# A change to a kernel

A Trainium2 kernel in raw Bass. Each change is traced through the code before it is run; then its result is given, and at the end why.

## The inputs

From the reference program:

~~~python
D_MODEL = 1024
BATCH = 1
SEQ = 1024
DEPTH = 2
DEC_BATCH = 8
DEC_SEQ = 4
PAST_LEN = 4096
PAGE_SIZE = 128
N_MIXERS = 2
N_ATTN_LAYERS = (DEPTH + 1) // 2
N_MLSTM_LAYERS = DEPTH // 2
N_META = 16
EPS = 1e-6
ATT_HEADS = 16
ATT_KV_HEADS = 4
ATT_GROUP = ATT_HEADS // ATT_KV_HEADS
ATT_HEAD_DIM = D_MODEL // ATT_HEADS
WINDOW = 128
ATT_BLOCK = 128
NUM_BUCKETS = 32
MAX_DISTANCE = 128
ML_HEADS = 4
ML_DK = (D_MODEL // 2) // ML_HEADS
ML_DV = D_MODEL // ML_HEADS
ML_CHUNK = 64
GATE_SOFTCAP = 15.0
D_FF = 4 * D_MODEL
kernel_name = "hybrid_swa_sink_mlstm_decoder_step"
~~~

The reference program's inputs, by name, type and shape:

~~~text
x_prompt: float32 [1, 1024, 1024]
x_sample: float32 [8, 4, 1024]
cache_k: float32 [1, 8, 128, 4, 64]
cache_v: float32 [1, 8, 128, 4, 64]
state_C: float32 [1, 8, 4, 128, 256]
state_n: float32 [1, 8, 4, 128]
state_m: float32 [1, 8, 4]
meta_tokens: float32 [16, 1024]
rel_table: float32 [32, 16]
norm_mix: float32 [2, 1024]
norm_mlp: float32 [2, 1024]
attn_w_qkv: float32 [1, 1024, 1536]
attn_q_norm: float32 [1, 64]
attn_k_norm: float32 [1, 64]
attn_sinks: float32 [1, 16]
attn_w_o: float32 [1, 1024, 1024]
mlstm_w_in: float32 [1, 1024, 3072]
mlstm_w_gate: float32 [1, 1024, 8]
mlstm_b_gate: float32 [1, 8]
mlstm_out_norm: float32 [1, 1024]
mlstm_w_out: float32 [1, 1024, 1024]
mlp_w_up: float32 [2, 1024, 4096]
mlp_w_down: float32 [2, 4096, 1024]
~~~

## The kernel

This version passes the check below. Parts that the changes do not touch are left out, as marked.

~~~python
from contextlib import ExitStack
import numpy as np
import concourse.bass as bass
from concourse import mybir
F32 = mybir.dt.float32
F32R = mybir.dt.float32r
ACT = mybir.ActivationFunctionType
ALU = mybir.AluOpType
AX = mybir.AxisListType.X
P = 128
D = 1024
KC = D // P
SEQ, META, NB, NS = 1024, 16, 8, 4
SAMPLE = NB * NS
BLK = 128
NBLK = SEQ // BLK
COL_S = SEQ
COL_M = SEQ + SAMPLE
T = SEQ + SAMPLE + META
TG = 358
TP = 3 * TG
TG1 = COL_M // 3
# ... lines 23 to 26 left out
MH, DK, DV = 4, 128, 256
VH = DV + 1
# ... lines 29 to 36 left out
U_IN = U_MLP0 + 8
U_OUT = U_IN + 24
# ... lines 39 to 45 left out
def outs_through(u):
    if u < U_MLP0:
        return u + 1
    if u < U_IN:
        return N_MLP0 + 2 * (u - U_MLP0) - 6
    if u < U_OUT:
        return N_IN + 1 + (u - U_IN) + 1
# ... lines 53 to 55 left out
def is_down(u):
    return U_MLP0 + 4 <= u < U_IN or U_MLP1 + 4 <= u < U_END
# ... lines 58 to 83 left out
def shape_constants():
    c = {}
    c["ident"] = np.eye(P, dtype=np.float32)
# ... lines 87 to 109 left out
def scan_constant():
    keep = np.ones((MH, TP), np.float32)
    keep[:, 0:SEQ:BLK] = 0.0
    keep[:, COL_S:COL_M:NS] = 0.0
    keep[:, COL_M] = 0.0
# ... lines 115 to 120 left out
CONST_COLS = CONST_AT["head_ones"][0]
CONST_ALL = _n
def build(nc, a, out, scratch):
    with ExitStack() as ctx:
# ... lines 125 to 132 left out
        BUF = 4320
        R5 = R4 + 2 * BUF + 1088
        R6 = R5 + BUF
        RC = R6 + BUF
# ... lines 137 to 139 left out
        def at(name, offset, shape, dt=F32):
            return nc.alloc_sbuf_tensor_at(name, shape, dt, offset=offset)
# ... lines 142 to 175 left out
        at_c = RC + (CONST_COLS * 4 + 31) // 32 * 32
        gains = at("gains", at_c, [P, 5, KC])
        qk_gain = at("qk_gain", at_c + 320, [P, 2])
        gain_rows = at("gain_rows", at_c + 352, [5 * KC, P])
        sinks = at("sinks", at_c + 160, [P, QH])
        nsinks = at("nsinks", at_c + 224, [P, QH])
        eps = at("eps", at_c + 288, [P, 1])
        tokout = [at(f"tokout{i}", at_c + 352 + i * 1024, [P, 256]) for i in range(2)]
        head_ones_r = at("head_ones_r", at_c + 352 + 1024, [P, P], F32R)
        gain_of = (0, 2, 1, 3)
        ident = cst[:, slice(*CONST_AT["ident"])]
        ones = cst[:, slice(*CONST_AT["ones"])]
        head_ones = at("head_ones", at_c + 352 + 512, [P, P])[:, :]
        ps = ctx.enter_context(nc.psum_tensor("ps", [P, 8, 512], F32))
        ssq = at("ssq", at_c + 352 + 2048 + 384 + 96 + KC * 2 * MH * 4, [P, TILES])
        def grp(ap):
            return ap.rearrange("p (g n) -> p g n", g=3)
        def grp1(ap):
            return ap[:, 0:COL_M].rearrange("p (g n) -> p g n", g=3)
# ... lines 195 to 210 left out
        x_saved, x1_saved = sem("x_saved"), sem("x1_saved")
# ... lines 212 to 282 left out
        def pe_unit(pe, u, n, hi, lo, sides=None, first_norm=None, side_at=(2, 4, 6), w=TG):
# ... lines 284 to 286 left out
            for k in range(KC):
                if first_norm is not None:
                    pe.wait_ge(norm_lo, part_base(first_norm) + k + 1)
                if sides and k in side_at:
                    sides(side_at.index(k))
# ... lines 292 to 300 left out
        def norm_cols(m):
            return slice(0, COL_M if m == 3 else TP)
# ... lines 303 to 361 left out
        small = [(head_ones, a["const"][:, CONST_COLS:CONST_ALL])]
        for half in range(2):
            small += [(qk_gain[HD * half:HD * half + HD, 0:1], a["attn_q_norm"].rearrange("a d -> d a")),
                      (qk_gain[HD * half:HD * half + HD, 1:2], a["attn_k_norm"].rearrange("a d -> d a"))]
        for s in range(4):
            gp, ip = divmod(s, 2)
            small += [(sinks[:, 4 * s:4 * s + 4].rearrange("p (a b) -> p a b", a=2),
# ... lines 369 to 378 left out
        def x_save(sp, c0, c1):
# ... lines 380 to 382 left out
            sp.dma_start(scratch["x0"][:, :, t], x[:, :, t]).then_inc(x_saved, 16)
# ... lines 384 to 389 left out
        def turn_x_pe(pe, c):
            x_tile_wait(pe, c)
            n = x_rows(c)
            for half in range(2):
# ... lines 394 to 396 left out
                for f in range(4):
                    last = nc.tensor.transpose(ps[:, turn_banks[c][half], f * P:f * P + n],
                                               tok(c)[:, (4 * half + f) * P:(4 * half + f + 1) * P], ident[0:n, 0:n])
# ... lines 400 to 421 left out
        def diag_pool(pool):
            for c in range(TILES):
# ... lines 424 to 433 left out
                nc.gpsimd.tensor_tensor(diag[0:n, c * P:c * P + n], ident[0:n, 0:n],
# ... lines 435 to 450 left out
        def first_group_pe(pe, u, g, sides=None, between=None):
# ... lines 452 to 454 left out
            for k in range(KC):
                if u == 0:
                    pe.wait_ge(norm_hi, KC * g + k + 1)
                if sides:
                    sides(k)
# ... lines 460 to 473 left out
        def gains_pe(pe):
            pe.wait_ge(gains_in, 48)
            nc.tensor.transpose(ps[:, 3, 0:5 * KC], gain_rows[:, :], ident[0:5 * KC, 0:5 * KC]
# ... lines 477 to 553 left out
        def first_units_dve(dve):
# ... lines 555 to 574 left out
            dve.wait_ge(const_in, 16 * len(small))
# ... lines 576 to 582 left out
            dve.wait_ge(x_saved, 32)
# ... lines 584 to 621 left out
        def side_bank(s):
            return 4 if s >= 3 * (V_LAST - 1) else 6 + s % 2
        def qkv_side_pe(pe, u, g):
# ... lines 625 to 630 left out
            if u >= V_UNITS:
                pe.wait_ge(head_lo, u - V_UNITS + 1)
                o = ps[:, side_bank(s), 0:TG]
# ... lines 634 to 636 left out
            else:
                pe.wait_ge(out_free, u + 1)
                src = vT
                for t in range(4 * g, min(4 * g + 4, TILES)):
                    n = x_rows(t)
                    last = nc.tensor.transpose(ps[0:n, side_bank(s), (t % 4) * P:(t % 4) * P + P],
                                               src[:, t * P:t * P + n], ident)
# ... lines 644 to 651 left out
        def qkv_side_act(act, u, groups=range(3)):
            for g in groups:
# ... lines 654 to 659 left out
                nc.scalar.activation(head_rstd[:, g, :], ps[:, side_bank(3 * u + g), 0:TG], ACT.Ln,
# ... lines 661 to 664 left out
        def qkv_act(act):
            for u in range(1, 12):
# ... lines 667 to 671 left out
                if u == V_UNITS:
                    act.wait_ge(const_in, 16 * len(small))
# ... lines 674 to 680 left out
        def qkv_side_dve(dve, u, groups=range(3)):
            for g in groups:
# ... lines 683 to 689 left out
                else:
                    dve.wait_ge(vt_ready, 3 * u + g + 1)
                    if u == 0 and g == 0:
                        dve.wait_ge(x_saved, 32)
                        dve.wait_ge(norm_hi, 3 * KC)
                    n, tiles = (P, 4) if g < 2 else (LAST, 1)
                    nc.vector.tensor_copy(
                        v_tok[0:n, 4 * g:4 * g + tiles, u * P:(u + 1) * P],
                        ps[0:n, side_bank(3 * u + g), :].rearrange("p (t n) -> p t n", t=4)[:, 0:tiles, :]
# ... lines 699 to 722 left out
        def turns_pe(pe, n):
            bank = 6 + n % 2
            if V_TURNS <= n < CACHE_TURNS:
                t0 = 2 * (n - V_TURNS)
                for i, t in enumerate(range(t0, min(t0 + 2, TILES))):
                    nr = x_rows(t)
                    nc.tensor.transpose(ps[0:nr, bank, 2 * BLK + P * i:2 * BLK + P * i + P], vT[:, t * P:t * P + nr],
                                        ident)
            elif CACHE_TURNS <= n < CACHE_TURNS + 2:
                t, nr = cache_src[n - CACHE_TURNS]
                for gp in range(2):
                    nc.tensor.transpose(ps[0:nr, bank, 2 * BLK + P * gp:2 * BLK + P * gp + P],
                                        kn[:, gp, t * P:t * P + nr], ident)
# ... lines 736 to 780 left out
        def line_write(sp):
            sp.wait_ge(line_c, 1)
            sp.dma_start(scratch["line"][:, 0:COPIES, :], line[:, :].unsqueeze(1).to_broadcast([QH, COPIES, LINE])
                         ).then_inc(line_out, 16)
        def bias_read(sp):
            sp.wait_ge(line_out, 16)
            sp.wait_ge(x_saved, 32)
# ... lines 788 to 801 left out
        at_s = at_c + 352 + 2048
# ... lines 803 to 819 left out
        def block_of(n):
            step, b = divmod(n, TILES)
            if b == 0:
                return (COL_M, META), (0, None, 0), BLK, BLK + META, step
            col = BLK * (b - 1)
            if b == 1:
                return (col, BLK), (COL_M, None, META), BLK - META, 2 * BLK, step
# ... lines 827 to 847 left out
        def att_transpose_pe(pe, n):
# ... lines 849 to 852 left out
            for k in range(4):
                bank = 4 + k // 2
                for part, (c0, nk) in enumerate(((k0, npk), (BLK, nq))):
                    if nk:
                        o = ps[0:nk, bank, (k % 2) * 2 * BLK + part * BLK:][:, 0:nq]
                        last = nc.tensor.transpose(o, prob_of(n, slice(0, nq), k, slice(c0, c0 + nk)),
                                                   ident[0:nq, 0:nq])
# ... lines 860 to 969 left out
        def att_scale_pool(pool, n):
# ... lines 971 to 974 left out
            nc.gpsimd.tensor_tensor(pr, pr, stat[0:nq, b3, 4, :].unsqueeze(2).to_broadcast([nq, 4, k1 - k0]),
# ... lines 976 to 1065 left out
        small += [(s_sink[64 * half:64 * half + 64, 0:1],
# ... lines 1067 to 1081 left out
        def spread_dve(dve):
# ... lines 1083 to 1087 left out
            for gp in range(2):
                for par in range(2):
# ... lines 1090 to 1092 left out
                    src = q[rows, 4 * gp:4 * gp + 4, COL_S:COL_M].rearrange("p c (b i) -> p b c i", i=NS)
                    nc.vector.tensor_copy(dst, src).then_inc(q_spread, 1)
        def turn_k_pe(pe, j):
# ... lines 1096 to 1100 left out
            for i in range(4):
                b = 4 * (j % 2) + i
                last = nc.tensor.transpose(ps[:, j % 2, P * i:P * i + P],
                                           k_raw[:, b, P * (j // 2):P * (j // 2) + P], ident)
# ... lines 1105 to 1113 left out
        def sample_bias_pool(pool):
# ... lines 1115 to 1117 left out
            nc.gpsimd.tensor_copy(sb_new[:, :, 0:WIN], s_bias[:, 0:WIN].unsqueeze(1).to_broadcast([P, 4, WIN])
# ... lines 1119 to 1125 left out
        def sample_scores_pe(pe):
# ... lines 1127 to 1129 left out
            for t in range(4):
                for c, ncol, keys in ((0, WIN, lambda gp, b: kcT[:, gp, b, :]),
                                      (WIN, SAMPLE, lambda gp, b: kn[:, gp, COL_S:COL_M])):
# ... lines 1133 to 1156 left out
        def sample_scale_dve(dve):
# ... lines 1158 to 1162 left out
            nc.vector.tensor_tensor(s_prob[:, :, :], s_prob[:, :, :],
                                    s_stat[:, 5, :].unsqueeze(2).to_broadcast([P, 4, SK]), ALU.mult
                                    ).then_inc(ss_dve, 1)
        def sample_turn_pe(pe):
            pe.wait_ge(ss_dve, 8)
            for t in range(4):
                nc.tensor.transpose(ps[:, 7, P * t:P * t + P], s_prob[:, t, 0:WIN], ident)
            for t in range(4):
                last = nc.tensor.transpose(ps[0:SAMPLE, 6, P * t:P * t + P], s_prob[:, t, WIN:SK], ident)
# ... lines 1172 to 1192 left out
        def sample_o(gp, par):
            rows = slice(HD * par, HD * par + HD)
            src = ps[rows, 6, 256 * gp:256 * gp + 256].rearrange("p (b h c i) -> p b h c i", b=NB, h=2, i=NS)
            hi, lo = (o[rows, 4 * gp:4 * gp + 4, COL_S:COL_M].rearrange("p c (b i) -> p b c i", i=NS)
# ... lines 1197 to 1270 left out
        def mlp_cols(layer):
            return (slice(0, T), TG, grp) if layer == 0 else (slice(0, COL_M), TG1, grp1)
        def half_cols(layer):
            return (T if layer == 0 else COL_M) // 2
# ... lines 1275 to 1785 left out
        stage = at("stage", R6, [P, TP])
        qk = at("qk", R3, [P, KC, TP])
        v = at("v", R0, [P, TILES, MH, VH])
# ... lines 1789 to 1800 left out
        sw_s = at("sw_s", R4 + 4096, [P, SAMPLE])
        cst_ = at("c_state", R4 + BUF, [P, MH, VH])
        n0_rows = at("n0_rows", R4 + 2048, [NB * MH, P])
        y_tok = at("y_tok", R2 + 2048, [P, MH, DV])
        y_g = at("y_g", R2 + 6144, [P, KC, P])
        qz = at("qz", R2 + 10240, [P, MH, NB, SAMPLE])
        y_s = at("y_s", R2 + 14336, [P, DV])
        y_gs = at("y_gs", R2 + 15360, [P, KC, SAMPLE])
        c0_a = at("c0_a", R2 + 21536, [P, 3, MH, VH])
        c0_b = at("c0_b", R0 + 2 * MH * VH * 4, [P, NB - 3, MH, VH])
        kb = [at(f"kb{i}", (at_c + 352 + 1152, R4 + 2 * BUF)[i], [P, 2, P], F32R) for i in range(2)]
        k_f = at("k_f", R0, [P, MH, P])
        v_f = at("v_f", R0 + 2048, [P, MH, VH])
        k_hl = at("k_hl", R0 + 32928, [P, MH, P], F32R)
        v_hl = at("v_hl", R0 + 28800, [P, MH, VH + 1], F32R)
        own_batch = at("own_batch", at_c + 3200, [P, NB])
        k_weight = at("k_weight", at_c + 3232, [P, 1])
        k_f_junk = at("k_f_junk", at_c + 3264, [P, NB])
        n_rows = at("n_rows", R0 + 34368 + 1024, [NB * MH + MH, P])
        n_cols = at("n_cols", R0 + 34368 + 1536, [P, NB * MH + MH])
        colv = at("colv", at_c + 352, [P, TILES, 2 * MH])
        mlast = at("mlast", at_c + 352 + 288, [P, MH])
        wk0 = at("wk0", at_c + 352 + 320, [P, MH])
        a_sb = at("a_sb", at_c + 352 + 352, [P, 2, MH])
        yst = at("yst", at_c + 352 + 384, [P, 5, MH])
# ... lines 1826 to 1832 stand in the diff
        bg15 = at("bg15", at_g + 32, [2 * MH, 1])
        causal = cst[:, slice(*CONST_AT["causal"])]
        own_causal = cst[:, slice(*CONST_AT["own_causal"])]
        small += [(bgate[:, :], a["mlstm_b_gate"].rearrange("l g -> g l")),
                  (wg_raw[:, :, :], a["mlstm_w_gate"][0].rearrange("(k p) n -> p k n", p=P))]
        wg_gained, f_moved = sem("wg_gained"), sem("f_moved")
        keep_in, gate_dve, gate_act = sem("keep_in"), sem("gate_dve"), sem("gate_act")
        vt2_ready, v2_taken, og_done, og_out = (sem(s) for s in
            ("vt2_ready", "v2_taken", "og_done", "og_out"))
        og_in = [sem(f"og_in{i}") for i in range(4)]
        o_sig = sem("o_sig")
        v_ones = sem("v_ones")
        cols_in, cols_ready, rows_out, mlast_in, wk0_ready = (sem(s) for s in (
            "cols_in", "cols_ready", "rows_out", "mlast_in", "wk0_ready"))
        bc_in = [sem("bc_in0"), sem("bc_in1")]
        (bc_free, kT_ready, st_ready, dm_ready, decay_ready, sw_ready, kts_ready, qs_ready, num_ready, dd_step,
         sq_ready, z_ready, ln_z, r_ready, ytok_ready, yT_ready, y_ready, yhi_ready, ylo_ready,
         cup_ready, c_new) = (sem(s) for s in (
             "bc_free", "kT_ready", "st_ready", "dm_ready", "decay_ready", "sw_ready", "kts_ready", "qs_ready",
             "num_ready", "dd_step", "sq_ready", "z_ready", "ln_z", "r_ready", "ytok_ready", "yT_ready", "y_ready",
             "yhi_ready", "ylo_ready", "cup_ready", "c_new"))
        (s_in, s_mm, s_masked, s_decay, s_prep, s_n0, qz_ready, c0_in, s_num, s_sq, s_max, s_z, s_ln, s_r, s_y,
         s_turned, s_gated, s_hi, s_lo) = (sem(s) for s in (
             "s_in", "s_mm", "s_masked", "s_decay", "s_prep", "s_n0", "qz_ready", "c0_in", "s_num", "s_sq", "s_max",
# ... lines 1857 to 1860 left out
        sk_step, sk_out, sk_in, sk_hi, sk_lo = den_done, line_out, const_in, ss_exp, ss_dve
# ... lines 1862 to 1906 left out
        def gates_dve2(dve):
# ... lines 1908 to 1917 left out
            do(nc.vector.memset(m_prev[:, COL_M:T], 0.0))
# ... lines 1919 to 1926 left out
            do(nc.vector.memset(jump[:, COL_S:COL_M:NS], NEG))
            do(nc.vector.tensor_copy(u_s[:, :], rows_u[0:MH, COL_S:COL_M]))
            do(nc.vector.tensor_tensor(u_s[:, 0:SAMPLE:NS], u_s[:, 0:SAMPLE:NS], m0[:, :], ALU.max))
            do(nc.vector.tensor_tensor_scan(m_rel[:, COL_M:T], jump[:, COL_M:T], rows_u[0:MH, COL_M:T], 0.0,
# ... lines 1931 to 1933 left out
            do(nc.vector.tensor_tensor_scan(m_rel[:, COL_S:COL_M], jump[:, COL_S:COL_M], u_s[:, :], 0.0,
# ... lines 1935 to 1937 left out
            do(nc.vector.tensor_copy(m_prev[:, BLK:SEQ].rearrange("p (c n) -> p c n", n=BLK),
                                     m_abs[:, BLK - 1:SEQ - 1:BLK].unsqueeze(2).to_broadcast([MH, NBLK - 1, BLK])))
            do(nc.vector.tensor_copy(m_prev[:, COL_S:COL_M].rearrange("p (b n) -> p b n", n=NS),
                                     m0[:, :].unsqueeze(2).to_broadcast([MH, NB, NS])))
# ... lines 1942 to 1952 left out
        def gates_out(pool):
# ... lines 1954 to 1956 left out
            pool.dma_start(out[11][0].rearrange("b h -> h b"), m_abs[:, COL_S + NS - 1:COL_M:NS],
# ... lines 1958 to 1964 left out
        def mlast_load(sp):
            sp.wait_ge(rows_out, 64)
            sp.wait_ge(out_ready, N_IN + 1)
            sp.dma_start(mlast[SAMPLE:LAST, :].unsqueeze(2), line_src(T - 1, [[0, META], [TP, MH], [1, 1]]),
                         allow_slow_non_contiguous=True).then_inc(mlast_in, 16)
        def s_loads(sp):
# ... lines 1971 to 1973 left out
            sp.dma_start(sc[:, 0:1], line_src(2 * MH * TP + COL_S, cols), allow_slow_non_contiguous=True
                         ).then_inc(s_in, 16)
            sp.dma_start(sc[:, 1:2], line_src(3 * MH * TP + COL_S, cols), allow_slow_non_contiguous=True
                         ).then_inc(s_in, 16)
            sp.dma_start(dec_s[:, :], line_src(COL_S, [[TP, MH], [0, SAMPLE], [1, SAMPLE]])).then_inc(s_in, 16)
            sp.dma_start(w_s[:, :, :], line_src(MH * TP + COL_S, [[0, P], [TP, MH], [1, SAMPLE]])
# ... lines 1980 to 1989 left out
                pool.wait_ge(out_ready, N_OUT)
            if c > 2 and c != 4:
                pool.wait_ge(bc_free, c - 2)
            pool.dma_start(bc_of(c), line_src(BLK * (c - 1), [[0, P], [TP, 2 * MH], [1, BLK]])
                         ).then_inc(bc_in[(c + 1) % 2], 16)
        def bc_wait(eng, c):
            eng.wait_ge(bc_in[(c + 1) % 2], 16 * ((c + 1) // 2))
        def cols_load(sp, tiles):
            sp.wait_ge(rows_out, 64)
            sp.wait_ge(out_ready, N_IN + 1)
            for t in tiles:
                n = x_rows(t)
                sp.dma_start(colv[0:n, t, :].unsqueeze(2), line_src(2 * MH * TP + t * P, [[1, n], [TP, 2 * MH], [1, 1]]),
                             allow_slow_non_contiguous=True).then_inc(cols_in, 16)
        def cols_dve(dve):
            dve.wait_ge(cols_in, 16 * TILES)
            floor2 = colv[:, 0:NBLK, MH:2 * MH]
            nc.vector.tensor_tensor(floor2, floor2, floor2, ALU.mult).then_inc(cols_ready, 1)
        def in_side_pe(pe, vc, g):
            s = 3 * vc + g
# ... lines 2010 to 2026 stand in the diff
            for h in range(MH):
                nc.tensor.matmul(ps[32 * h:32 * h + 32, 7, 0:P], qk[:, MH + h, COL_S:COL_M], ident,
                                 start=True, stop=True)
            for h in range(MH):
                nc.tensor.matmul(ps[32 * h:32 * h + 32, 7, P:P + SAMPLE], qk[:, MH + h, COL_S:COL_M],
# ... lines 2032 to 2037 stand in the diff
            nc.vector.tensor_tensor(dec_s[:, :], dec_s[:, :], own_causal, ALU.add).then_inc(s_masked, 1)
        def s_decay_act(act):
            act.wait_ge(s_masked, 1)
            nc.scalar.activation(dec_s[:, :], dec_s[:, :], ACT.Exp, bias=sc[:, 0:1]).then_inc(s_decay, 1)
        def s_prep_dve(dve):
            dve.wait_ge(s_mm, 1)
            dve.wait_ge(s_decay, 1)
            nc.vector.tensor_scalar(own_batch[:, :], own_causal[:, NS - 1:SAMPLE:NS], 0.0, None, ALU.is_ge
                                    ).then_inc(sk_step, 1)
            dve.wait_ge(sk_step, SK_STEP + 1)
            nc.vector.tensor_tensor_reduce(out=k_f_junk[:, :], in0=dec_s[:, NS - 1:SAMPLE:NS], in1=own_batch[:, :],
                                           scale=1.0, scalar=0.0, op0=ALU.mult, op1=ALU.add,
                                           accum_out=k_weight[:, 0:1]).then_inc(sk_step, 1)
            dve.wait_ge(sk_step, SK_STEP + 2)
            nc.vector.tensor_scalar(k_s[:, :], ps[:, 7, 0:P], k_weight[:, 0:1], None, ALU.mult)
            nc.vector.tensor_copy(n_s[:, :], ps[:, 7, 256:256 + NB * MH])
# ... lines 2054 to 2060 stand in the diff
                    sides = lambda g: s_prep_pe(pe) if g == 2 else None
                pe_unit(pe, U_IN + c, N_IN + 1 + c, h_hi, h_lo, sides, first_norm=2 if c == 0 else None,
                        w=TG if MH <= c < 16 else TG1)
        def in_side_dve(dve, vc):
            if vc == 0:
                dve.wait_ge(gate_act, 4)
# ... lines 2067 to 2073 stand in the diff
                n, tiles = (P, 4) if g < 2 else (LAST, 1)
                nc.vector.tensor_copy(
# ... lines 2076 to 2084 stand in the diff
                if c == 0:
                    gates_act1(act)
                if c == 1:
                    gates_act2(act)
                if c == 8:
                    s_decay_act(act)
                if c == 23:
                    act.preload_act_table_set("natural_log_exp_and_others")
                    wk0_act(act)
                    decay_act(act, 1)
                if c >= 16:
                    act.wait_ge(out_free, N_IN + c + 2)
                    o = stage[:, 0:COL_M] if c < 23 else og[:, KC - 1, 0:COL_M]
                    nc.scalar.activation(o, o, ACT.Sigmoid).then_inc(o_sig, 1)
        def in_dve(dve):
            for c in range(24):
                n = N_IN + 1 + c
                split_lo_static(dve, U_IN + c + AHEAD)
                if c == 20:
                    cols_dve(dve)
                if c == 7:
# ... lines 2106 to 2121 left out
                elif c < 16:
                    times_rstd(grp(stage[:, :]), n)
                else:
                    times_rstd(grp1(stage[:, :] if c < 23 else og[:, KC - 1, :]), n, w=TG1)
# ... lines 2126 to 2128 left out
                if 16 <= c < 23:
                    oc = c - 16
                    dve.wait_ge(o_sig, oc + 1)
                    nc.vector.tensor_scalar(stage[:, 0:COL_M], stage[:, 0:COL_M], gains[:, 4, oc:oc + 1], None, ALU.mult
                                            ).then_inc(og_done, 1)
        def og_pool(pool):
            for oc in range(KC - 1):
                pool.wait_ge(og_done, oc + 1)
                if oc:
                    pool.wait_ge(og_out, 16 * oc)
                pool.dma_start(scratch["og"][:, oc, 0:COL_M], stage[:, 0:COL_M]).then_inc(og_out, 16)
        OG_PARTS = (slice(0, BLK), slice(BLK, SEQ // 2), slice(SEQ // 2, SEQ), slice(COL_S, COL_M))
        def og_load(sp):
            sp.wait_ge(out_ready, N_OUT)
            sp.wait_ge(og_out, 16 * (KC - 1))
            for i, cols in enumerate(OG_PARTS):
                sp.dma_start(og[:, 0:KC - 1, cols], scratch["og"][:, 0:KC - 1, cols]).then_inc(og_in[i], 16)
        def last_og_dve(dve):
            dve.wait_ge(o_sig, KC)
            last = og[:, KC - 1, 0:COL_M]
            nc.vector.tensor_scalar(last, last, gains[:, 4, KC - 1:KC], None, ALU.mult).then_inc(og_done, 1)
        def chunk_of(c):
            return (COL_M, META) if c == 0 else (BLK * (c - 1), BLK)
        def hview(bank, n, rows=P):
            return ps[0:rows, bank, 0:MH * n].rearrange("p (h n) -> p h n", h=MH)
        def keys_pe(pe, c):
            if c:
                pe.wait_ge(kts_ready, c)
                if c == 1:
# ... lines 2158 to 2164 stand in the diff
            last.then_inc(kT_ready, 1)
        def scores_pe(pe, c):
            cs = slice(BLK * (c - 1), BLK * c)
            if c > 1:
                pe.wait_ge(sw_ready, c - 1)
            for h in range(MH):
                last = nc.tensor.matmul(ps[:, 7, P * h:P * h + P], qk[:, MH + h, cs], qk[:, h, cs],
                                        start=True, stop=True)
            last.then_inc(st_ready, 1)
        def first_keys_pe(pe, g):
            if g == 0:
                keys_pe(pe, 0)
            elif g == 1:
                scores_pe(pe, 1)
            else:
                states_pe(pe, 0)
        def heads_of(c):
            return (3, 0, 1, 2) if c == 1 else (0, 1, 2, 3)
        def outputs_pe(pe, c):
            pe.wait_ge(qs_ready, c)
            if c > 1:
                pe.wait_ge(ytok_ready, c - 1)
            for h in heads_of(c):
# ... lines 2188 to 2192 left out
                nc.tensor.matmul(ps[:, h, 0:VH], qk[:, h, BLK * (c - 1):BLK * c], cst_[:, h, :],
# ... lines 2194 to 2196 left out
                nc.tensor.matmul(ps[:, h, 0:VH], sw[:, h, :], v[:, c - 1, h, :], start=False, stop=True
# ... lines 2198 to 2200 left out
        def states_pe(pe, c):
# ... lines 2202 to 2205 left out
            for h in range(MH):
                if c:
                    pe.wait_ge(c_new, 4 * c + h - 1)
                nc.tensor.matmul(ps[:, state_bank(c, h), 0:VH], kts[rows, h, :], v[rows, t, h, :],
                                 start=True, stop=True).then_inc(cup_ready, 1)
        def turn_pe(pe, c):
            pe.wait_ge(ytok_ready, c)
            for f in range(KC):
                last = nc.tensor.transpose(ps[:, 2 + f // 4, P * (f % 4):P * (f % 4) + P],
                                           y_tok[:, f // 2, P * (f % 2):P * (f % 2) + P], ident)
# ... lines 2216 to 2228 left out
        def dm_pool(pool, c):
# ... lines 2230 to 2234 left out
            nc.gpsimd.tensor_tensor(dm[:, :, :], causal.unsqueeze(1).to_broadcast([P, MH, P]),
# ... lines 2236 to 2245 left out
        def qz_pool(pool):
            nc.gpsimd.memset(qz[:, :, :, :], 0.0).then_inc(qz_ready, 1)
            pool.wait_ge(qz_ready, 1)
            for b in range(NB):
                bs = slice(NS * b, NS * b + NS)
                last = nc.gpsimd.tensor_tensor(qz[:, :, b, bs], qk[:, 0:MH, COL_S + NS * b:COL_S + NS * b + NS],
# ... lines 2252 to 2274 left out
        def keys_dve(dve, c):
# ... lines 2276 to 2279 left out
            else:
                dve.wait_ge(wk0_ready, 1)
                rows, wk = slice(SAMPLE, LAST), wk0[SAMPLE:LAST, :].unsqueeze(2)
# ... lines 2283 to 2285 left out
        def states_dve(dve, c, heads=range(MH)):
            if c:
                dve.wait_ge(bc_free, c)
            for h in heads:
                dve.wait_ge(cup_ready, 4 * c + h + 1)
                if c == 0:
                    ins = nc.vector.tensor_copy(cst_[:, h, :], ps[:, state_bank(c, h), 0:VH])
                else:
                    dve.wait_ge(c_new, 4 * c - 3 + h)
                    ins = nc.vector.scalar_tensor_tensor(out=cst_[:, h, :], in0=cst_[:, h, :],
                                                         scalar=a_sb[:, c % 2, h:h + 1],
                                                         in1=ps[:, state_bank(c, h), 0:VH],
# ... lines 2298 to 2320 left out
                                    og[:, :, BLK * (c - 1):BLK * c], ALU.mult).then_inc(y_ready, 1)
        def y_lo_dve(dve, c):
            cs = slice(BLK * (c - 1), BLK * c)
            dve.wait_ge(yhi_ready, c)
            nc.vector.tensor_tensor(y_lo[:, :, cs], y_g[:, :, :], y_hi[:, :, cs].bitcast(F32), ALU.subtract
                                    ).then_inc(ylo_ready, 1)
        def chunks_dve(dve):
            keys_dve(dve, 1)
            last_og_dve(dve)
            nc.vector.tensor_copy(c0_a[:, :, :, DV:VH], n_s[:, 0:3 * MH].rearrange("p (b h a) -> p b h a", b=3, a=1)
                                  ).then_inc(s_n0, 1)
            for c in range(1, TILES):
                root_dve(dve, c)
                states_dve(dve, c, (0, 1))
                if c < NBLK:
                    scores_dve(dve, c + 1)
                else:
                    nc.vector.tensor_copy(c0_b[:, :, :, DV:VH], n_s[:, 3 * MH:].rearrange(
                        "p (b h a) -> p b h a", b=NB - 3, a=1)).then_inc(s_n0, 1)
                states_dve(dve, c, (2, 3))
                if c < NBLK:
                    keys_dve(dve, c + 1)
                else:
                    dve.wait_ge(c_new, 4 * TILES)
                    nc.vector.tensor_copy(n_cols[:, NB * MH:].unsqueeze(2), cst_[:, :, DV:VH])
                    s_root_dve(dve)
                y_gate_dve(dve, c)
                y_lo_dve(dve, c)
                if c == NBLK - 1:
                    stack_k_dve(dve)
            s_gate_dve(dve)
            stack_v_dve(dve)
        def wk0_act(act):
            act.wait_ge(cols_in, 16 * TILES)
            act.wait_ge(mlast_in, 16)
            for h in range(MH):
                last = nc.scalar.activation(wk0[SAMPLE:LAST, h:h + 1], mlast[SAMPLE:LAST, h:h + 1], ACT.Exp,
                                            bias=colv[SAMPLE:LAST, NBLK, h:h + 1])
            last.then_inc(wk0_ready, 1)
        def decay_act(act, c):
            act.wait_ge(dm_ready, c)
            if c > 1:
                act.wait_ge(sw_ready, c - 1)
                act.wait_ge(kts_ready, c)
            for h in range(MH):
                last = nc.scalar.activation(decay[:, h, :], dm[:, h, :], ACT.Exp, bias=colv[:, c - 1, h:h + 1])
            last.then_inc(decay_ready, 1)
        def squares_act(act, c):
            if c > 1:
                act.wait_ge(z_ready, c - 1)
                act.wait_ge(yT_ready, c - 1)
            for i, h in enumerate(heads_of(c)):
                act.wait_ge(num_ready, 4 * (c - 1) + i + 1)
                nc.scalar.activation(y_tok[:, h, :], ps[:, h, 0:DV], ACT.Square, scale=DV ** -0.5,
                                     accum_out=yst[:, 2, h:h + 1])
            nc.scalar.activation(yst[:, 0, :], ps[:, 0:MH, DV], ACT.Square).then_inc(sq_ready, 1)
        def root_act(act, c):
            act.wait_ge(z_ready, c)
            nc.scalar.activation(yst[:, 3, :], yst[:, 3, :], ACT.Ln).then_inc(ln_z, 1)
            act.wait_ge(ln_z, c)
            nc.scalar.activation(yst[:, 4, :], yst[:, 3, :], ACT.Exp, scale=-0.5).then_inc(r_ready, 1)
        def y_tok_act(act, c):
            act.wait_ge(r_ready, c)
            for h in range(MH):
                last = nc.scalar.activation(y_tok[:, h, :], ps[:, h, 0:DV], ACT.Copy, scale=yst[:, 4, h:h + 1])
            last.then_inc(ytok_ready, 1)
        def y_hi_act(act, c):
            act.wait_ge(y_ready, c)
            nc.scalar.activation(y_hi[:, :, BLK * (c - 1):BLK * c], y_g[:, :, :], ACT.Copy).then_inc(yhi_ready, 1)
        def chunks_act(act):
            for c in range(1, TILES):
                squares_act(act, c)
                if c == 1:
                    decay_act(act, 2)
                root_act(act, c)
                y_tok_act(act, c)
                if c + 2 < TILES:
                    decay_act(act, c + 2)
                if c == NBLK:
                    s_out_act(act)
                y_hi_act(act, c)
                if c == NBLK - 1:
                    stack_k_act(act)
            s_hi_act(act)
            stack_v_act(act)
        SC = slice(COL_S, COL_M)
        UPDATES = (3, 4, 5, 6, 0, 1, 2, 7)
        def c0_of(b):
            return c0_a[:, b, :, :] if b < 3 else c0_b[:, b - 3, :, :]
        def state_c(t, b):
            return t[0, b].rearrange("h k v -> k h v")
        def c0_load(sp):
            for b in range(NB):
                if b >= 3:
                    sp.wait_ge(cup_ready, 4 * (b + 1))
                sp.dma_start(c0_of(b)[:, :, 0:DV], state_c(a["state_C"], b)).then_inc(c0_in, 16)
                if b == 3:
                    stack_sample_sp(sp)
            sp.wait_ge(c_new, 4 * TILES)
# ... lines 2420 to 2430 stand in the diff
            for b in range(NB):
                for h in range(MH):
                    last = nc.tensor.matmul(ps[32 * h:32 * h + 32, 7, 0:VH], qz[:, h, b, :], c0_of(b)[:, h, :],
                                            start=False, stop=b == NB - 1)
            last.then_inc(s_num, 1)
        def s_out_act(act):
            act.wait_ge(s_num, 1)
            nc.scalar.activation(y_s[:, :], ps[:, 7, 0:DV], ACT.Square, scale=DV ** -0.5, accum_out=sc[:, 3:4])
            nc.scalar.activation(sc[:, 2:3], ps[:, 7, DV:VH], ACT.Square).then_inc(s_sq, 1)
            act.wait_ge(s_z, 1)
            nc.scalar.activation(sc[:, 5:6], sc[:, 5:6], ACT.Ln).then_inc(s_ln, 1)
            act.wait_ge(s_ln, 1)
            nc.scalar.activation(sc[:, 6:7], sc[:, 5:6], ACT.Exp, scale=-0.5).then_inc(s_r, 1)
            act.wait_ge(s_r, 1)
            nc.scalar.activation(y_s[:, :], ps[:, 7, 0:DV], ACT.Copy, scale=sc[:, 6:7]).then_inc(s_y, 1)
        def s_root_dve(dve):
            dve.wait_ge(s_sq, 1)
            dve.wait_ge(s_masked, 1)
            nc.vector.tensor_tensor(sc[:, 4:5], sc[:, 2:3], sc[:, 1:2], ALU.max).then_inc(s_max, 1)
            dve.wait_ge(s_max, 1)
            nc.vector.scalar_tensor_tensor(out=sc[:, 5:6], in0=sc[:, 4:5], scalar=EPS, in1=sc[:, 3:4],
                                           op0=ALU.mult, op1=ALU.add).then_inc(s_z, 1)
        def s_turn_pe(pe):
            pe.wait_ge(s_y, 1)
            for half in range(2):
                last = nc.tensor.transpose(ps[:, 6, P * half:P * half + P], y_s[:, P * half:P * half + P], ident)
            last.then_inc(s_turned, 1)
        def s_gate_dve(dve):
            dve.wait_ge(s_turned, 1)
            dve.wait_ge(og_in[3], 16)
            nc.vector.tensor_tensor(y_gs[:, :, :].rearrange("p (h a) t -> p h a t", a=2),
                                    ps[:, 6, 0:2 * P].rearrange("p (a h t) -> p h a t", a=2, h=MH),
                                    og[:, :, SC].rearrange("p (h a) t -> p h a t", a=2), ALU.mult
                                    ).then_inc(s_gated, 1)
            dve.wait_ge(s_hi, 1)
            nc.vector.tensor_tensor(y_lo[:, :, SC], y_gs[:, :, :], y_hi[:, :, SC].bitcast(F32), ALU.subtract
                                    ).then_inc(s_lo, 1)
        def s_hi_act(act):
            act.wait_ge(s_gated, 1)
            nc.scalar.activation(y_hi[:, :, SC], y_gs[:, :, :], ACT.Copy).then_inc(s_hi, 1)
        KW_AT = 2 * BLK * BLK
        def stack_sample_sp(sp):
# ... lines 2473 to 2479 stand in the diff
            for c in range(4):
                sp.dma_start(k_f[32 * c:32 * c + 32, :, :], line_src(KW_AT, [[P, SAMPLE], [P * SAMPLE, MH], [1, P]])
                             ).then_inc(sk_in, 16)
        def stack_k_act(act):
            act.wait_ge(sk_in, 16 * len(small) + 16 * 8)
            nc.scalar.activation(k_hl[:, :, :], k_f[:, :, :], ACT.Copy).then_inc(sk_hi, 1)
        def stack_v_act(act):
            act.wait_ge(cup_ready, 4 * TILES)
            nc.scalar.activation(v_hl[:, :, 0:VH], v_f[:, :, :], ACT.Copy).then_inc(sk_hi, 1)
        def stack_k_dve(dve):
            dve.wait_ge(sk_hi, SK_HI + 1)
            low = slice(2 * SAMPLE, P)
            nc.vector.tensor_tensor(k_hl[low, :, :], k_f[low, :, :], k_hl[low, :, :].bitcast(F32), ALU.subtract
                                    ).then_inc(sk_lo, 1)
        def stack_v_dve(dve):
            dve.wait_ge(sk_hi, SK_HI + 2)
            nc.vector.memset(v_hl[:, :, VH:VH + 1].bitcast(F32), 0.0)
            for r in (SAMPLE, 3 * SAMPLE):
                low = slice(r, r + SAMPLE)
                nc.vector.tensor_tensor(v_hl[low, :, 0:VH], v_f[low, :, :], v_hl[low, :, 0:VH].bitcast(F32),
                                        ALU.subtract).then_inc(sk_lo, 1)
        def kb_pool(pool):
            pool.wait_ge(sk_lo, SK_LO + 1)
            pool.wait_ge(s_num, 1)
            for i, b in enumerate(UPDATES):
                for pair in range(2):
                    if i >= 1:
                        pool.wait_ge(sm_cup, 4 * (i - 1) + 2 * pair + 2)
                    nc.gpsimd.tensor_tensor(kb[pair][:, :, :], k_hl[:, 2 * pair:2 * pair + 2, :].bitcast(F32),
                                            own_batch[:, b:b + 1].unsqueeze(2).to_broadcast([P, 2, P]), ALU.mult
                                            ).then_inc(sm_kb, 1)
        def update_pe(pe, i, pair):
# ... lines 2512 to 2516 left out
            for h in (2 * pair, 2 * pair + 1):
                nc.tensor.matmul(ps[:, 6 + h % 2, 0:VH + 1], kb[pair][:, h % 2, :], v_hl[:, h, :],
                                 start=True, stop=True).then_inc(sm_cup, 1)
        def update_dve(dve, i):
            b = UPDATES[i]
            c0b = c0_of(b)
            for h in range(MH):
                dve.wait_ge(sm_cup, 4 * i + h + 1)
                nc.vector.scalar_tensor_tensor(out=c0b[:, h, :], in0=c0b[:, h, :],
                                               scalar=w_s[:, h, NS * b + NS - 1:NS * b + NS],
                                               in1=ps[:, 6 + h % 2, 0:VH], op0=ALU.mult, op1=ALU.add
                                               ).then_inc(sm_c, 1)
            dve.wait_ge(sm_c, 4 * i + 4)
            nc.vector.tensor_copy(n_cols[:, MH * b:MH * b + MH].unsqueeze(2), c0b[:, :, DV:VH]).then_inc(sm_n, 1)
        def c0_store(sp, j):
            for i in (2 * j, 2 * j + 1):
                sp.wait_ge(sm_c, 4 * i + 4)
                sp.dma_start(state_c(out[9], UPDATES[i]), c0_of(UPDATES[i])[:, :, 0:DV]).then_inc(c0_out[j], 16)
        def x2_load_f(sp, f):
# ... lines 2536 to 2539 left out
            sp.dma_start(x2[:, f, 0:COL_M], scratch["x1"][:, f, 0:COL_M]).then_inc(x2_in[f], 16)
# ... lines 2541 to 2545 left out
        def n_pe(pe):
            pe.wait_ge(sm_n, NB)
            nc.tensor.transpose(ps[0:NB * MH + MH, 6, 0:P], n_cols[:, :], ident).then_inc(n_t, 1)
# ... lines 2549 to 2558 left out
        def out_pe(pe):
# ... lines 2560 to 2569 left out
            for c in range(1, KC):
                sides, at_k = None, (2, 4, 6)
                if c < 5:
                    sides = lambda g, c=c: update_pe(pe, 2 * (c - 1) + g // 2, g % 2)
                    at_k = (1, 3, 5, 7)
                if c == 6:
                    sides = lambda g: n_pe(pe) if g == 0 else None
                pe_unit(pe, U_OUT + c, N_OUT + c, y_hi, y_lo, sides, side_at=at_k, w=TG1)
# ... lines 2578 to 2625 left out
        def token_cols(t):
            return slice(t * P, t * P + P) if t < NBLK else slice(COL_M - P, COL_M)
# ... lines 2628 to 2639 left out
        def y_turn_pe(pe, i):
            y_free(pe, i)
            if i < Y_HALF:
                for n, t in enumerate(pair_tiles(i)):
                    for f in range(2):
                        last = nc.tensor.transpose(ps[:, y_bank(i), 256 * n + P * f:256 * n + P * f + P],
                                                   x2[:, 6 + f, token_cols(t)], ident)
            elif i < Y_PAIR:
# ... lines 2648 to 2651 left out
                for f in range(4):
                    last = nc.tensor.transpose(ps[0:n, y_bank(i), P * f:P * f + P], x2[:, f, t * P:t * P + n], ident)
            else:
                if i == Y_PAIR:
                    pe.wait_ge(out_free, Y_OUTS)
                for n, t in enumerate(pair_tiles(i - Y_PAIR)):
                    r = x_rows(t)
                    for f in range(2):
                        last = nc.tensor.transpose(ps[0:r, y_bank(i), 256 * n + P * f:256 * n + P * f + P],
                                                   x2[:, 4 + f, t * P:t * P + r], ident)
# ... lines 2662 to 2756 left out
        def _(sp):
            load_x(sp)
            for r in range(U_MLP0 // 2):
# ... lines 2760 to 2763 left out
                if r == 1:
                    x_save(sp, 0, 6)
                    for dst, src in small:
                        sp.dma_start(dst, src, allow_slow_non_contiguous=True).then_inc(const_in, 16)
                    x_save(sp, 6, TILES)
                if r == 2:
                    line_write(sp)
                if r == 3:
                    bias_read(sp)
                if r == U_MLP0 // 2 - 2:
                    sample_loads(sp)
                    caches_v(sp)
                    caches_k(sp)
                    reload_x(sp)
            mlp_sp(sp, 0, U_MLP0)
            for r in range(U_IN // 2, U_MLP1 // 2):
                sp.wait_ge(w_lo_ready, 2 * r - 2)
                if r < U_OUT // 2:
                    load_cols(sp, a["mlstm_w_in"][0], r, 256 * (r - U_IN // 2))
                else:
                    load_cols(sp, a["mlstm_w_out"][0], r, 256 * (r - U_OUT // 2))
                if 5 <= r - U_IN // 2 < 8:
                    cols_load(sp, range(3 * (r - U_IN // 2 - 5), 3 * (r - U_IN // 2 - 5) + 3))
# ... lines 2787 to 2792 stand in the diff
                    x2_load(sp)
                if r == U_OUT // 2 + 2:
                    c0_store(sp, 0)
                if r == U_OUT // 2 + 3:
                    c0_store(sp, 1)
                    c0_store(sp, 2)
                    x2_load_f(sp, 5)
                    c0_store(sp, 3)
                    x2_load_f(sp, 6)
                    x2_load_f(sp, 7)
            mlp_sp(sp, 1, U_MLP1)
            y_store(sp)
        @block.gpsimd
        def _(pool):
            nc.gpsimd.memset(rel_ext[BUCKETS:BUCKETS + 1, :], 1.0).then_inc(rel_one, 1)
            pool.wait_ge(rel_one, 1)
            nc.gpsimd.memset(diag[:, NBLK * P:TP], 0.0).then_inc(rel_one, 1)
            bias_pool(pool)
            diag_pool(pool)
            for n in range(NG + 1):
                if n:
# ... lines 2814 to 2856 left out
        def _(dve):
# ... lines 2858 to 2865 left out
            nc.vector.tensor_tensor(wg_raw[:, :, :], wg_raw[:, :, :],
                                    gains[:, gain_of[2], :].unsqueeze(2).to_broadcast([P, KC, 2 * MH]), ALU.mult
# ... lines 2868 to 2894 left out
_OUTS = [(1, SEQ, D), (NB, NS, D),
         (1, 1, WIN, KH, HD), (1, 1, WIN, KH, HD), (1, NB, WIN, KH, HD), (1, NB, WIN, KH, HD),
         (1, 1, MH, DK, DV), (1, 1, MH, DK), (1, 1, MH),
         (1, NB, MH, DK, DV), (1, NB, MH, DK), (1, NB, MH)]
# ... lines 2899 to 2919 left out
~~~

## The check

Each version is built for the chip and then run in the instruction-level simulator with its race detector on. The run must end, and the outputs must be finite and agree with the reference within bounds. A version can fail by a data race, a semaphore race, a deadlock, NaN or inf, wrong values, a read of memory that it has not written, or a refusal by the build. The simulator fills memory that was never written with NaN and refuses most reads of bytes that still belong to an earlier tile.

## Change 1, to the kernel above

~~~diff
--- before.py
+++ after.py
@@ -1826,7 +1826,8 @@
         sc = at("sc", at_c + 352 + 480, [P, 8])
         dec_s = at("dec_s", at_c + 352 + 512, [P, SAMPLE])
         w_s = at("w_s", at_c + 352 + 640, [P, MH, SAMPLE])
-        v_s = at("v_s", at_c + 352 + 1152, [P, VH])
+        sw_0 = at("sw_0", at_c + 352 + 1152, [SAMPLE, MH, SAMPLE])
+        sw_moved = x_saved
         k_s = at("k_s", at_c + 352 + 2208, [P, P])
         n_s = at("n_s", at_c + 160, [P, NB * MH])
         bgate = at("bgate", at_g, [2 * MH, 1])
@@ -2010,17 +2011,16 @@
             if s == 1:
                 pe.wait_ge(s_prep, 1)
             if s >= 2:
-                pe.wait_ge(v2_taken, 4 * ((s - 2) // 3) + ((s - 2) % 3 + 1 if (s - 2) % 3 < 2 else 4))
+                pe.wait_ge(v2_taken, s - 1)
             pe.wait_ge(out_free, N_IN + 1 + 8 + vc + 1)
             for t in range(4 * g, min(4 * g + 4, TILES)):
                 n = x_rows(t)
                 last = nc.tensor.transpose(ps[0:n, side_bank(s), (t % 4) * P:(t % 4) * P + P],
                                            stage[:, t * P:t * P + n], ident)
-            if g == 2:
-                h32 = 32 * (vc // 2)
-                last = nc.tensor.matmul(ps[h32:h32 + SAMPLE, side_bank(s), P:2 * P], stage[:, COL_S:COL_M], ident,
-                                        start=True, stop=True)
             last.then_inc(vt2_ready, 1)
+        def in_sides_pe(pe, vc, at):
+            for g in ((0, 1), (), (2,))[at]:
+                in_side_pe(pe, vc, g)
         def s_prep_pe(pe):
             pe.wait_ge(out_free, N_IN + 1 + 8)
             pe.wait_ge(s_in, 16 * 5)
@@ -2032,6 +2032,10 @@
                                  qk[:, h, COL_S:COL_M], start=True, stop=True)
             nc.tensor.transpose(ps[:, 7, 256:256 + NB * MH], n0_rows[:, :], ident[0:NB * MH, 0:NB * MH]
                                 ).then_inc(s_mm, 1)
+        def sw_move(sp):
+            sp.wait_ge(s_prep, 1)
+            for h in range(MH):
+                sp.dma_start(sw_0[:, h, :], sw_s[32 * h:32 * h + SAMPLE, :]).then_inc(sw_moved, 16)
         def s_mask_dve(dve):
             dve.wait_ge(s_in, 16 * 5)
             nc.vector.tensor_tensor(sc[:, 1:2], sc[:, 1:2], sc[:, 1:2], ALU.mult)
@@ -2054,7 +2058,7 @@
             nc.vector.tensor_tensor(sw_s[:, :], ps[:, 7, P:P + SAMPLE], dec_s[:, :], ALU.mult).then_inc(s_prep, 1)
         def in_pe(pe):
             for c in range(24):
-                sides = (lambda g, c=c: in_side_pe(pe, c - 9, g)) if 9 <= c < 17 else None
+                sides = (lambda g, c=c: in_sides_pe(pe, c - 9, g)) if 9 <= c < 17 else None
                 if c == 23:
                     sides = lambda g: first_keys_pe(pe, g)
                 if c == 8:
@@ -2067,7 +2071,6 @@
                 dve.wait_ge(stored, 16 * 2)
                 nc.vector.memset(v[SAMPLE:64, NBLK, :, :], 0.0).then_inc(v_ones, 1)
                 dve.wait_ge(v_ones, 1)
-                nc.vector.memset(v_s[:, DV:VH], 1.0)
                 nc.vector.memset(v[:, :, :, DV:VH], 1.0)
             for g in range(3):
                 dve.wait_ge(vt2_ready, 3 * vc + g + 1)
@@ -2076,9 +2079,6 @@
                     v[0:n, 4 * g:4 * g + tiles, vc // 2, P * (vc % 2):P * (vc % 2) + P],
                     ps[0:n, side_bank(3 * vc + g), :].rearrange("p (t n) -> p t n", t=4)[:, 0:tiles, :]
                 ).then_inc(v2_taken, 1)
-            h32 = slice(32 * (vc // 2), 32 * (vc // 2) + SAMPLE)
-            nc.vector.tensor_copy(v_s[h32, P * (vc % 2):P * (vc % 2) + P],
-                                  ps[h32, side_bank(3 * vc + 2), P:2 * P]).then_inc(v2_taken, 1)
         def in_act(act):
             for c in range(24):
                 split_hi_static(act, U_IN + c + AHEAD)
@@ -2158,7 +2158,7 @@
                     pe.wait_ge(c_new, 4)
                 cs, n = slice(BLK * (c - 1), BLK * c), BLK
             else:
-                pe.wait_ge(v2_taken, 32)
+                pe.wait_ge(v2_taken, 24)
                 cs, n = slice(COL_S, T), LAST
             for h in range(MH):
                 last = nc.tensor.transpose(ps[0:n, 6, P * h:P * h + P], qk[:, MH + h, cs], ident)
@@ -2420,11 +2420,11 @@
             sp.dma_start(state_c(out[6], 0), cst_[:, :, 0:DV]).then_inc(c_out, 16)
         def s_num_pe(pe):
             pe.wait_ge(sw_ready, NBLK)
-            pe.wait_ge(s_prep, 1)
-            pe.wait_ge(v2_taken, 32)
+            pe.wait_ge(sw_moved, 32 + 16 * MH)
+            pe.wait_ge(v2_taken, 24)
             for h in range(MH):
                 r = slice(32 * h, 32 * h + 32)
-                nc.tensor.matmul(ps[r, 7, 0:VH], sw_s[r, :], v_s[r, :], start=True, stop=False)
+                nc.tensor.matmul(ps[r, 7, 0:VH], sw_0[:, h, :], v[0:SAMPLE, NBLK, h, :], start=True, stop=False)
             pe.wait_ge(qz_ready, 2)
             pe.wait_ge(s_n0, 2)
             pe.wait_ge(c0_in, 16 * NB)
@@ -2473,7 +2473,7 @@
             sp.wait_ge(s_prep, 1)
             sp.dma_start(line_src(KW_AT, [[P, P], [1, P]]), k_s[:, :]).then_inc(sk_out, 16)
             sp.wait_ge(cup_ready, 12)
-            sp.wait_ge(v2_taken, 32)
+            sp.wait_ge(v2_taken, 24)
             for c in range(4):
                 sp.dma_start(v_f[32 * c:32 * c + 32, :, :], v[0:SAMPLE, NBLK, :, :]).then_inc(sk_in, 16)
             sp.wait_ge(sk_out, SK_OUT + 16)
@@ -2787,6 +2787,8 @@
                 if r == U_IN // 2 + 4:
                     mlast_load(sp)
                     s_loads(sp)
+                if r == U_IN // 2 + 7:
+                    sw_move(sp)
                 if r == U_OUT // 2 + 1:
                     og_load(sp)
                     c0_load(sp)
~~~

### Trace

1. Hunks in order.
 - Allocations: `v_s` (1028 B at at_c+1504) goes. `sw_0` [32, 4, 32] (512 B) takes its start, and `sw_moved` is an alias of `x_saved`.
 - `in_side_pe`: the `v2_taken` wait becomes `s - 1`, the g == 2 extra matmul goes, and `in_sides_pe` regroups the sides.
 - `sw_move`: four DMAs `sw_s` → `sw_0`.
 - `in_pe`: the sides of c = 9..16 call `in_sides_pe`.
 - `in_side_dve`: the memset of `v_s` and its copy (one `v2_taken` increment per vc) go.
 - `keys_pe`, `stack_sample_sp`: 32 → 24.
 - `s_num_pe`: waits on `sw_moved` 96 and `v2_taken` 24. The bank 7 matmuls now read `sw_0[:, h, :]` and `v[0:SAMPLE, NBLK, h, :]`.
 - SP: `sw_move` at r = U_IN//2+7.

2. `v2_taken` counts. Each (vc, g) copy now increments once, so 8·3 = 24. Side s reuses the bank of s−2. Copy s−2 is increment number s−1, and s = 2 waits 1, s = 12 waits 11, s = 23 waits 22. The wait is exact while `side_bank` alternates 6 and 7. `V_LAST`, which decides bank 4, is in a left-out line. The waits for 24 match the total.

3. Can `in_sides_pe` deadlock? Index 0 issues g = 0 and 1, index 1 nothing, index 2 g = 2. For vc = 0, s = 1 waits `s_prep` 1, whose producers need only `s_mm` from unit c = 8 and `s_decay`. For vc = 1, s = 3 waits 2, an increment of vc = 0's g = 1. Both are earlier work, and all three groups are still issued. No cycle shows in the printed lines.

4. `sw_moved`. The printed waits treat 32 as the total of `x_saved` from two `x_save` calls, and four DMAs of 16 bring it to 96. `s_num_pe` waits 32 + 16·4 = 96, the full total, so partial counts of several DMAs cannot satisfy it. The Trainium skill on DMA says only the full increment means that the data landed; here the wait is for all of it. `bias_read` waits 32 earlier on the same SP queue, and the early DVE waits for 32 precede `s_prep`, which gates the move. This closes on the printed users.

5. `sw_0` bytes. `sw_0` covers at_c+1504..2016. `kb[0]` begins at the same byte, but `kb_pool` does `pool.wait_ge(s_num, 1)`, after the last numerator matmul. `head_ones_r` at at_c+1376..1888 belongs to the attention phase, and `v_s` was written over those bytes from vc = 0. The source `sw_s` is complete at `s_prep` 1, for which `sw_move` waits. Each DMA takes its 32 partitions from dim 0.

6. Operand legality of the new matmul. Both inputs start at partition 0 with K = 32, and the output is rows 32h..32h+31 of bank 7, M = 32, 257 columns. Both are F32. Each `start=True` clears bank 7 in its own quadrant only, per the Trainium skill's PSUM page, so the four groups stay independent. Legal.

7. Who owns `v[0:32, NBLK]` when `s_num_pe` reads it? One tile of `v` is 4·257·4 = 4112 B. Tile 8 is R0+32896..37008. Tensors over it:
 - `k_hl`: R0+32928..34976, all 128 partitions.
 - `v_hl`: R0+28800..32928, which meets its first 32 bytes.
 - `n_rows`: R0+35392..35904, 36 partitions.
 - `n_cols`: R0+35904..36048, all 128 partitions.
 `c0_b` ends at 8224 + 5·4112 = 28784, below it. Before the change, the sample rows of tile 8 were read here by the `v_f` DMA. `stack_k_act` waits for that DMA through `sk_in` before writing `k_hl`. The numerator used `v_s`, outside this region. The read has moved later.

8. Where does the new read sit on PE? `s_num_pe` contains `pe.wait_ge(s_n0, 2)`. The second `s_n0` increment comes in `chunks_dve` at c = 8, after `states_dve(dve, 8, (0, 1))`, which waits `cup_ready` 33 and 34 from `states_pe(8)`. So `states_pe(8)` must precede `s_num_pe`, or PE would block for ever. The call order itself is left out, but this follows from printed waits.

9. `k_hl` against the read. ACT writes `k_hl` in iteration c = 7 (`if c == NBLK - 1: stack_k_act(act)`). DVE waits `sk_hi` in `stack_k_dve` at the end of its c = 7. `states_pe(8)` at h = 2 waits `c_new` 4·8+2−1 = 33, the first state of DVE's c = 8, issued after that wait. So the write is finished before PE reaches `s_num_pe`. It is ordered, but the wrong way: `v[0:32, 8, 0, 8:]`, all of head 1 and the first columns of head 2 hold copies of `k_f`. The numerators of those heads are finite and wrong on every schedule.

10. `n_cols` against the read. At c = 8 DVE runs `dve.wait_ge(c_new, 4 * TILES)` and then `nc.vector.tensor_copy(n_cols[:, NB * MH:].unsqueeze(2), cst_[:, :, DV:VH])`. It writes columns 32..35, bytes R0+36032..36048 on all partitions. Head 3 of tile 8 starts at 32896 + 3·1028 = 35980, so the write hits `v[:, 8, 3, 13:17]`. PE's h = 3 matmul reads exactly these in partitions 0..31.

11. Is there an order for that pair?
 - Read before write: the DVE write is behind `c_new` 36, which depends on `cup_ready` 36 from `states_pe(8)`. That comes before `s_num_pe`, so it proves nothing about its reads. The DVE wait that follows from the numerator, `s_sq` in `s_root_dve`, comes after the `n_cols` copy.
 - Write before read: the copy has no `then_inc`. The next DVE increment is `s_max` in `s_root_dve`, behind `s_sq`, behind `s_num` itself. So nothing could tell PE that the copy is done before `s_num_pe`. The waits ahead of the first four matmuls (`sw_ready` 8, `sw_moved` 96, `v2_taken` 24) are all met by earlier work.
 Neither direction is ordered, wherever the hidden list places `s_num_pe` after `states_pe(8)`. This is a data race in SBUF between PE's read and DVE's write.

12. Remaining places. `v_hl` is written after `cup_ready` 36 in `stack_v_act`, following `s_out_act`, which waits `s_num` 1, so it is behind the read. The `update_dve` writes of `n_cols` follow `sm_cup`, behind `kb_pool`'s `s_num` wait. The ones column of tile 8 is still set by `v[:, :, :, DV:VH]`.

13. Weighing. Counts, banks and the DMA move hold. The fault is the lifetime of tile 8 of `v`. The clobber by `k_hl` is ordered and would show only in the final comparison, as wrong values. The `n_cols` write is unordered with the head 3 read on every schedule, and the race detector meets it during the run, before outputs are compared. The forecast is a data race, with wrong values as the alternative.

Verdict before the run: it fails with a data race (chance of passing: 3 in 100).

### Result

The version read memory that it had not written, or went out of bounds.

~~~text
RuntimeError: Attempt to read data for sbuf tensor v_139 (id: 96) accessed memory that's potentially conflicting with
  - k_hl_166 (line 141, 
~~~

## Trying a fix

Step 9 found this: `k_hl_166` is written over tile 8 of `v_139` before `s_num_pe` reads it; the message, cut after `line 141`, refuses that read. The numerator needs a surviving copy: `v_f`, rows 0 to 31, ones included, which also avoids step 10's `n_cols` overlap.

~~~diff
--- before.py
+++ after.py
@@ -2422,8 +2422,9 @@
             pe.wait_ge(sw_ready, NBLK)
             pe.wait_ge(sw_moved, 32 + 16 * MH)
+            pe.wait_ge(sk_in, 16 * len(small) + 16 * 8)
             pe.wait_ge(v2_taken, 24)
             for h in range(MH):
                 r = slice(32 * h, 32 * h + 32)
-                nc.tensor.matmul(ps[r, 7, 0:VH], sw_0[:, h, :], v[0:SAMPLE, NBLK, h, :], start=True, stop=False)
+                nc.tensor.matmul(ps[r, 7, 0:VH], sw_0[:, h, :], v_f[0:SAMPLE, h, :], start=True, stop=False)
             pe.wait_ge(qz_ready, 2)
             pe.wait_ge(s_n0, 2)
~~~

`v_f` spans R0+2048 to R0+6160, clear of `c0_b`, `k_hl` and `n_cols`, and `stack_v_act` needs it later anyway. The new wait repeats the full count of `stack_k_act`, which `states_pe(8)` already depends on, so no cycle is added. Both operands start at partition 0. The remaining risk is a second fault: an unprinted user of the bytes of `sw_0`, or of the shared `x_saved` count. Chance of passing: 85 in 100.

The patched version passed the check.

The run confirms that the numerator can take its sample rows from `v_f`; the patched version was not run on a chip. The patch cures the fault, and the `sk_in` wait adds no order that `states_pe(8)` did not already bring. It gives up the direct read of `v`. The `v2_taken` wait of 24 in `s_num_pe` is now spare. No run tests the overlap of `n_cols` by itself.

## Why change 1 failed

The deciding rule is the check's refusal of a read of bytes that still belong to an earlier tile; the message applies it to a read through `v_139` of bytes that `k_hl_166` had taken. Before the change the numerator read `v_s`, at other bytes, and the last printed reader of tile 8's sample rows was the copy into `v_f`, for which `sk_in` holds back the overwrite.

On a chip (not run) the numerators of heads 0, 1 and part of 2 would take values of `k_f`: real harm, by the code's addresses and waits.

The trace in hindsight. Step 9 found the reported pair and proved its order correctly. Its sentence "The numerators of those heads are finite and wrong on every schedule" stopped at the value. Step 13 then said the clobber "would show only in the final comparison, as wrong values". That assumed the simulator lets such a read through, though the check states that it refuses a read of bytes that still belong to an earlier tile, here `k_hl`, which was written before the read.

Step 13 also ranked the `n_cols` race first. The trace's own figures say otherwise: the h = 0 matmul reads from R0+32896 to 33924, of which all but the first 32 bytes lie inside `k_hl`, while `n_cols` columns 32..35 meet only the h = 3 matmul. The loop `for h in range(MH)` issues h = 0 first, and the `k_hl` write is complete by then. The stale read is therefore met before the read that would race. The call list of PE is left out, so that `s_num_pe` follows `states_pe(8)` rests on the inference of step 8, and the message as printed does not name the matmul.

Recounted, the byte ranges of steps 7, 9 and 10 hold, as do the missing orders of step 11. The tensors still overlap in the patched version, but its numerator no longer reads tile 8, so neither write meets that read.

To carry over. When a change moves a late read from a private buffer to a tensor whose bytes later tensors reuse, list every overlapping write that is not ordered after that read. For most reads, the simulator catches an overwrite by another named tensor that is ordered before the read at the first such read, not at the final comparison; a write ordered neither way is a race.
